# A change to a kernel

A Trainium2 kernel in Tile. Each change is traced through the code before it is run; then its result is given, and at the end why.

## The inputs

From the reference program:

~~~python
D_MODEL = 2048
BATCH = 1
SEQ = 256
DEPTH = 2
DEC_BATCH = 8
DEC_SEQ = 4
PAST_LEN = 2048
PAGE_SIZE = 128
N_META = 16
CONV_K = 4
CHUNK = 64
MIX_W = D_MODEL
GROUP_W = MIX_W // 4
N_HEADS_GRP = 4
HEAD_V = GROUP_W // N_HEADS_GRP
DN_DK = HEAD_V
GLA_DK = HEAD_V // 2
RET_DK = HEAD_V // 2
GLA_RANK = 16
GLA_TAU = 16
LRU_BLOCKS = N_HEADS_GRP
LRU_C = 8
ROPE_BASE = 10000.0
EPS = 1e-6
DN_QKV_W = 3 * N_HEADS_GRP * DN_DK
IN_SIZES = (DN_QKV_W, N_HEADS_GRP, N_HEADS_GRP, GROUP_W,
            N_HEADS_GRP * GLA_DK, N_HEADS_GRP * GLA_DK, GROUP_W, GLA_RANK,
            N_HEADS_GRP * RET_DK, N_HEADS_GRP * RET_DK, GROUP_W, MIX_W)
IN_W = sum(IN_SIZES)
kernel_name = 'hymba_delta_lru_gla_retention_step'
~~~

The reference program's inputs, by name, type and shape:

~~~text
x_prompt: float32 [1, 256, 2048]
x_sample: float32 [8, 4, 2048]
state_delta: float32 [2, 8, 4, 128, 128]
state_delta_conv: float32 [2, 8, 3, 1536]
state_lru: float32 [2, 8, 512]
state_lru_conv: float32 [2, 8, 3, 512]
state_gla: float32 [2, 8, 4, 64, 128]
state_ret: float32 [2, 8, 4, 64, 128]
meta_tokens: float32 [16, 2048]
norm_w: float32 [2, 2048]
w_in: float32 [2, 2048, 6168]
conv_a: float32 [2, 4, 1536]
a_log: float32 [2, 4]
dt_bias: float32 [2, 4]
norm_a: float32 [2, 128]
conv_b: float32 [2, 4, 512]
conv_b_bias: float32 [2, 512]
lru_wa: float32 [2, 4, 128, 128]
lru_ba: float32 [2, 512]
lru_wx: float32 [2, 4, 128, 128]
lru_bx: float32 [2, 512]
lru_lambda: float32 [2, 512]
gla_w2: float32 [2, 16, 256]
gla_b2: float32 [2, 256]
norm_c: float32 [2, 128]
w_out: float32 [2, 2048, 2048]
final_norm: float32 [2048]
~~~

## The kernel

This version passes the check below. Parts that the changes do not touch are left out, as marked.

~~~python
import math
from contextlib import ExitStack
import numpy as np
import concourse.bass as bass
import concourse.tile as tile
from concourse import mybir
from concourse._compat import with_exitstack
F32 = mybir.dt.float32
F32R = mybir.dt.float32r
U8 = mybir.dt.uint8
AF = mybir.ActivationFunctionType
ALU = mybir.AluOpType
PSUM = bass.MemoryType.PSUM
DRAM = bass.MemoryType.DRAM
L = 2
T = 304
TP = 272
KT = 16
NM = 16
NIN = 49
CH = [(0, 128), (128, 128), (256, 48)]
LEVELS = [64, 32, 16, 8, 4, 2, 1]
LN = {64: 256, 32: 256, 16: 256, 8: 272, 4: 272, 2: 304, 1: 304}
MLEV = [16, 8, 4, 2, 1]
def tile_order():
    o = [("small", 0)]
    def mat(m):
        for p in range(2):
            o.extend([(m + "q", p), (m + "k", p), (m + "v", 2 * p), (m + "v", 2 * p + 1)])
# ... lines 30 to 38 left out
KU = 4
HB = 4
RB = 4
NH = KT // KU
NW = 18
NN = 18
NS9 = 5
KEEP = 6
LATE = 19
RETIRE = 32
BACKLOG = 2
QUEUE = 2.5
MARGIN = 0.25
SLACK = 0.4
SLICED = ("levm", "cst", "par", "bufs", "cvo", "o", "xs")
BIG = ("xh", "xl", "xf")
FT = 4
SPARE = 6
GATES = [4, 5, 6, 7, 0, 1, 8, 9, 10, 11, 12, 13, 14, 15, 2, 3]
ORDER = tile_order()
def columns(kind, i):
    if kind == "conv":
        return (128 * i if i < 12 else 1544 + 128 * (i - 12)), 128
    base = {"gq": 2056, "gk": 2312, "gv": 2568, "rq": 3096, "rk": 3352, "rv": 3608, "gate": 4120}[kind]
    return base + 128 * i, 128
PC = {}
_n = 0
for _l in range(L):
    for _k, _w in (("nw", 16), ("cva", 48), ("cvb", 16), ("cbb", 4), ("lba", 4), ("lbx", 4), ("lam", 4),
                   ("na", 1), ("nc", 1), ("glb", 2), ("al", 1), ("dtb", 1)):
        PC[_k, _l] = _n
        _n += _w
PC["fn"] = _n
NPAR = _n + 16
CC = {}
# ... lines 74 to 78 left out
NCST = _n
def seq_of(c, j):
    if c < 2:
        return 0, j
    return (0, j) if j < 16 else (1 + (j - 16) // 4, (j - 16) % 4)
def slot(u, j):
    if j < 16:
        return 32 * (j // 4) + 16 * u + 8 + j % 4
    b, t = (j - 16) // 4, (j - 16) % 4
    return 32 * (b % 4) + 16 * u + 4 * (b // 4) + t
def constants():
    f = np.float32
    c = np.zeros((128, NCST), f)
    def put(name, a):
        c[:, CC[name]:CC[name] + a.shape[1]] = a
    put("id", np.eye(128, dtype=f))
    mask = np.full((128, T), -1e30, f)
    diag = np.zeros((128, T), f)
    lev = np.zeros((128, len(MLEV), T), f)
    lg = np.log(f(1.0) - f(2.0) ** (f(-5.0) - np.arange(4, dtype=f))).astype(f)
    D = np.zeros((128, 4, T), f)
    FS = np.zeros((128, 2, T), f)
    TS = np.zeros((128, 3, 4), f)
# ... lines 102 to 139 left out
        for dst, src, n in ((0, 0, 4), (32, 4, 4), (64, 8, 16)):
# ... lines 141 to 144 left out
    pos = np.concatenate([np.arange(TP), np.tile(2048 + np.arange(4), 8)]).astype(f)
# ... lines 146 to 149 left out
    ret = np.stack([np.concatenate([rot, FS[:, p], D[:, 2 * p], D[:, 2 * p + 1]], 1) for p in range(2)])
# ... lines 151 to 160 left out
class Clocks:
    def __init__(self):
        self.t = dict.fromkeys("PAVGSD", 0.0)
        self.wrote, self.read, self.slot = {}, {}, {}
        self.ready = 0.0
        self.last = ""
    @property
    def pe(self):
        return self.t["P"]
    def key(self, ap):
        n = ap.tensor.name
        n = self.slot.get(n, n)
        if n.split("_")[0] in BIG:
            return n, ap.offset % (KT * T) // T
        return (n, ap.offset) if n.split("_")[0] in SLICED else n
    def seen(self, table, k, kind="-"):
        end, by = table.get(k, (0.0, kind))
        return end if by == kind else end + 0.1
    def free(self, ap):
        k = self.key(ap)
        return max(self.seen(self.wrote, k), self.seen(self.read, k))
    def settled(self, ap):
        return self.seen(self.wrote, self.key(ap)) + SLACK <= self.pe
    def op(self, kind, cost, outs, ins):
# ... lines 185 to 204 left out
        self.ready = max(self.ready, end + MARGIN)
def size(ap):
    n = 1
    for s in ap.shape[1:]:
        n *= s
    return n
def price(kind, name, n, ap, cols):
    if kind == "P":
        rate = 0.0009 if name == "transpose" else 0.00167 if cols is None else 0.000425
# ... lines 214 to 227 left out
class Engine:
    def __init__(self, real, kind, clocks):
        self.real, self.kind, self.clocks = real, kind, clocks
    def __getattr__(self, name):
        f = getattr(self.real, name)
        def call(*a, **k):
            r = f(*a, **k)
            aps = [x for x in a if hasattr(x, "tensor")]
            out = k["out"] if "out" in k else aps.pop(0)
            ins = aps + [v for q, v in k.items() if q != "out" and hasattr(v, "tensor")]
            cols = None if self.kind == "P" else sum(size(x) == 1 for x in ins)
            if self.kind == "P" and ins[0].dtype == F32R:
                cols = 1
            self.clocks.op(self.kind, price(self.kind, name, size(out), out, cols), [out], ins)
            return r
        return call
class Threads:
    def __init__(self, clocks):
        self.live, self.clocks = [], clocks
    def add(self, g, first=False):
        t = [g, self.clocks.ready]
        self.live.insert(0, t) if first else self.live.append(t)
    def poll(self, slack=BACKLOG):
        c = self.clocks
        for t in list(self.live):
            if t[1] > c.pe or max(c.t["A"], c.t["V"]) > c.pe + slack or c.t["S"] > c.pe + QUEUE:
                continue
            c.ready = 0.0
            try:
                next(t[0])
                t[1] = c.ready
            except StopIteration:
                self.live.remove(t)
    def idle(self):
        self.clocks.t["P"] += 0.2
        self.poll()
@with_exitstack
def trunk(ctx: ExitStack, tc: tile.TileContext, I, O):
    nc = tc.nc
    clk = Clocks()
    pe, act, dve, pool, sp = (Engine(e, k, clk) for e, k in ((nc.tensor, "P"), (nc.scalar, "A"), (nc.vector, "V"),
                                                             (nc.gpsimd, "G"), (nc.sync, "S")))
    mul, add, sub = ALU.mult, ALU.add, ALU.subtract
    table = [None]
    SETS = {AF.Exp: ("natural_log_exp_and_others",), AF.Ln: ("natural_log_exp_and_others",),
            AF.Silu: ("silu_and_others",), AF.Sigmoid: ("sigmoid_and_others",),
            AF.Tanh: ("sigmoid_and_others", "silu_and_others")}
    def tables(func):
        want = SETS.get(func)
        if want and table[0] not in want:
            nc.scalar.preload_act_table_set(want[0])
            clk.t["A"] += 1.3
            table[0] = want[0]
    def activ(out, in_, func, **kw):
        tables(func)
        act.activation(out, in_, func, **kw)
    def fetch(out, in_):
        sp.dma_start(out=out, in_=in_)
    def store(out, in_):
        r = clk.ready
        sp.dma_start(out=out, in_=in_)
        clk.ready = r
    def settled(*bs):
        while not all(clk.settled(b) for b in bs):
            yield
    one = ctx.enter_context(tc.tile_pool(name="one", bufs=1))
    wp = ctx.enter_context(tc.tile_pool(name="wp", bufs=3))
    two = ctx.enter_context(tc.tile_pool(name="two", bufs=2))
    pm = ctx.enter_context(tc.tile_pool(name="pm", bufs=2, space=PSUM))
    pb = ctx.enter_context(tc.tile_pool(name="pb", bufs=3, space=PSUM))
    dr = ctx.enter_context(tc.tile_pool(name="dr", bufs=1, space=DRAM))
    ctx.enter_context(tc.manual_schedule())
    cst = one.tile([128, NCST], F32, name="cst")
    par = one.tile([128, NPAR], F32, name="par")
    levm = one.tile([128, len(MLEV), T], U8, name="levm")
    ones = one.tile([128, 128], F32, name="ones")
    eps = one.tile([128, 4], F32, name="eps")
    def C(name, a=0, n=1):
        return cst[:, CC[name] + a:CC[name] + a + n]
    def PA(name, l, a=0, n=1):
        k = PC[name, l] if (name, l) in PC else PC[name]
        return par[:, k + a:k + a + n]
    ident = C("id", 0, 128)
    xh = one.tile([128, KT, T], F32R, name="xh", tag="xh")
    xl = one.tile([128, KT, T], F32R, name="xl")
    rstd = one.tile([128, T], F32, name="rstd")
    ssq = one.tile([128, T], F32, name="ssq")
    bufs = one.tile([128, 16, 24], F32, name="bufs")
    cvo = one.tile([128, 16, 27], F32, name="cvo")
    lst = one.tile([128, L, 4, 8], F32, name="lst")
    lso = one.tile([128, 4, 9], F32, name="lso")
    w2 = one.tile([128, L, 256], F32, name="w2")
    col = one.tile([128, 4, 3, 4], F32, name="col")
    rowt = one.tile([128, T], F32, name="rowt")
    coef = one.tile([128, 1], F32, name="coef")
    nlam = one.tile([128, 8], F32, name="nlam")
    glP = [one.tile([128, T], F32, name=f"glP{p}") for p in range(2)]
    zpad = [one.tile([128, 384], F32, name=f"z{i}") for i in range(2)]
    lx = {k: one.tile([128, 384], F32, name=f"lx{k}") for k in "de"}
    ktb = one.tile([112, 128], F32, name="ktb")
    vtb = one.tile([112, 128], F32, name="vtb")
    els = one.tile([128, 12], F32, name="els")
    tsb = one.tile([128, 4], F32, name="tsb")
    o_dram = dr.tile([128, KT, T], F32, name="o_dram")
    xs_dram = dr.tile([128, KT, T], F32, name="xs_dram")
    scr_rows = [dr.tile([8, T], F32, name=f"rows{l}") for l in range(L)]
    def place(i, dtype):
        return one.tile([128, T], dtype, name=f"m{i}", tag=f"m{i}")
# ... lines 336 to 338 left out
    wides = [[0.0, one.tile([128, 384], F32, name=f"g{i}")] for i in range(NW)]
    narrows = [[0.0, one.tile([128, T], F32, name=f"n{i}")] for i in range(NN)]
    spare, lent = [], {}
    S9s = [[0.0, one.tile([128, 9, 128], F32, name=f"s9_{i}")] for i in range(NS9)]
    at = {"e": 0}
    def lend(old):
        spare.clear()
        lent.clear()
        for i in range(2 * KT):
            b = place(i, F32)
            lent[id(b)] = i // 2
            spare.append([max([clk.pe] + [clk.free(t) for t in old]), b])
    def ripe(q):
        return [x for x in q if x[0] <= clk.pe]
    def choose(wide):
        w = ripe(wides)
        if wide:
            return wides, w
        m = [x for x in ripe(spare) if lent[id(x[1])] >= at["e"] - RETIRE]
        n = ripe(narrows)
        if m and (at["e"] < LATE or not n):
            return spare, sorted(m, key=lambda x: -lent[id(x[1])])
        return (narrows, n) if n else (wides, w if len(w) > KEEP else [])
    def take(n=1, wide=False):
        r = []
        while len(r) < n:
            q, c = choose(wide)
            if c:
                q.remove(c[0])
                r.append(c[0][1])
            else:
                yield
        return r if n > 1 else r[0]
    def take_now(wide=False):
        for _ in range(600):
            q, c = choose(wide)
            if c:
                q.remove(c[0])
                return c[0][1]
            bg.idle()
        raise RuntimeError("no buffer")
    def give(*bs):
        for b in bs:
            q = spare if id(b) in lent else wides if b.shape[1] == 384 else narrows
            q.append([clk.free(b), b])
    def claim(kt):
        i = GATES.index(kt)
        bs = [x for x in ripe(spare) if lent[id(x[1])] == i]
        if len(bs) < 2:
            return False
        for x in bs:
            spare.remove(x)
        mh[kt], ml[kt] = place(2 * i, F32R), place(2 * i + 1, F32R)
        return True
    def take9():
        while not ripe(S9s):
            yield
        x = min(ripe(S9s), key=lambda x: x[0])
        S9s.remove(x)
        return x[1]
    def give9(*bs):
        S9s.extend([clk.free(b), b] for b in bs)
    turn = {}
    def spin(t, tag, n):
        turn[tag] = (turn.get(tag, -1) + 1) % n
        clk.slot[t.tensor.name] = f"{tag}{turn[tag]}"
        return t
    def pt(tag):
        return spin(pb.tile([128, 512], F32, tag=tag, name=tag), tag, 3)
    def pmain():
        return spin(pm.tile([128, 512], F32, tag="main", name="main"), "main", 2)
    units = []
    for l in range(L):
        for ph, n in (("in", NIN), ("out", KT)):
            units += [(l, ph, e, q) for e in range(n) for q in range(NH) if ph == "out" or e or q == 0]
    units[:FT * NH + 1] = [(0, "in", e, q) for q in range(NH) for e in range(1, FT + 1)] + units[:1]
    raws, his, los = {}, {}, {}
    def load(u):
        if u >= len(units):
            return
        l, ph, e, q = units[u]
        raws[u] = spin(wp.tile([128, KU, 128], F32, tag="raw", name="raw", bufs=RB), "raw", RB)
        if ph == "in" and e == 0:
            store(raws[u], I["w_small"][l])
        else:
            store(raws[u], (I["w_in"][l, e - 1] if ph == "in" else I["w_out"][l, e])[:, KU * q:KU * q + KU, :])
    def split(u):
        if u >= len(units):
            return
        r = raws.pop(u)
        if units[u][1] == "in" and units[u][2] == 0:
            his[u] = los[u] = r
            return
        his[u] = spin(wp.tile([128, KU, 128], F32R, tag="hi", name="hi", bufs=HB), "hi", HB)
        los[u] = spin(wp.tile([128, KU, 128], F32R, tag="lo", name="lo", bufs=HB), "lo", HB)
        activ(his[u], r, AF.Copy)
        dve.tensor_sub(los[u], r, his[u].bitcast(F32))
    bg = Threads(clk)
    got = {}
    def need(*keys):
        while not all(k in got and (not hasattr(got[k], "tensor") or clk.settled(got[k])) for k in keys):
            yield
    def x_piece(l, kt, x):
        x_split(l, kt, x)
        squares(kt, x)
    def x_split(l, kt, x):
        nw = PA("nw", l, kt)
        activ(xh[:, kt, :], x, AF.Copy, scale=nw)
        dve.scalar_tensor_tensor(xl[:, kt, :], x, nw, xh[:, kt, :].bitcast(F32), op0=mul, op1=sub)
    def squares(kt, x, sq=None, last=False):
        a = ssq[:, T - x.shape[-1]:]
        if kt == 0:
            activ(a, x, AF.Square)
        else:
            if sq is None:
                sq = spin(two.tile([128, T], F32, tag="sq", name="sq"), "sq", 2)
            sq = sq[:, T - x.shape[-1]:]
            activ(sq, x, AF.Square)
            if last:
                return sq
            pool.tensor_add(a, a, sq)
    def finish_rstd(c0=0, more=None):
        ps = pt("e")
        r = rstd[:, c0:]
        pe.matmul(ps[:, c0:T], ones, ssq[:, c0:], start=True, stop=more is None)
        if more is not None:
            pe.matmul(ps[:, c0:T], ones, more, start=False, stop=True)
        activ(r, ps[:, c0:T], AF.Ln, scale=1.0 / 2048, bias=eps[:, 0:1])
        activ(r, r, AF.Exp, scale=-0.5)
    def seqs(t):
        return t[:, 275:331].rearrange("p (b s) -> p b s", s=7)
    def fours(t):
        return t[:, TP:T].rearrange("p (b s) -> p b s", s=4)
    def evac_conv(l, i, ps):
        ct = spin(two.tile([128, 332], F32, tag="ct", name="ct", bufs=3), "ct", 3)
        out = take_now()
        sv = seqs(ct)
        pool.memset(ct[:, 0:3], 0.0)
        pool.tensor_copy(out=sv[:, :, 0:3], in_=bufs[:, i, :].rearrange("p (b s) -> p b s", s=3))
        dve.tensor_mul(ct[:, 3:275], ps[:, 0:TP], rstd[:, 0:TP])
        dve.tensor_mul(sv[:, :, 3:7], fours(ps), fours(rstd))
        pool.tensor_copy(out=cvo[:, i, 0:3], in_=ct[:, 272:275])
        pool.tensor_copy(out=cvo[:, i, 3:27].rearrange("p (b s) -> p b s", s=3), in_=sv[:, :, 4:7])
        bg.add(conv_taps(l, i, ct, out), first=True)
    def conv_taps(l, i, ct, out):
        yield
        sv = seqs(ct)
        acc = spin(two.tile([128, 332], F32, tag="acc", name="acc"), "acc", 2)
# ... lines 487 to 499 left out
    def evac_plain(key, ps, scale=None, c0=0):
        t = take_now(key[0] in ("gk", "rk"))
        if scale is None:
            dve.tensor_mul(t[:, c0:T], ps[:, c0:T], rstd[:, c0:])
        else:
            dve.scalar_tensor_tensor(t[:, :T], ps[:, :T], scale, rstd, op0=mul, op1=mul)
        got[key] = t
    def rows_thread(l):
# ... lines 508 to 516 left out
        R = slice(0, 64)
# ... lines 518 to 529 left out
        dve.tensor_scalar(a[R, :T], a[R, :T], coef[R, 0:1], None, op0=mul)
        dve.tensor_tensor_scan(rowt[0:4, :], C("rm", 0, T)[0:4], a[0:4, :T], 0.0, op0=mul, op1=add)
        yield
        v = fours(rowt[0:4])
        dve.tensor_sub(b[0:4, 0:32].rearrange("p (b s) -> p b s", s=4),
                       v[:, :, 3:4].to_broadcast([4, 8, 4]), v)
        activ(rowt[32:36, :], a[32:36, :T], AF.Copy)
        for c0, n in ((0, 128), (128, 128), (256, 16)):
            activ(rowt[64:68, c0:c0 + n], rowt[0:4, c0:c0 + n], AF.Identity, scale=-1.0,
                  bias=rowt[0:4, c0 + n - 1:c0 + n])
        yield
        activ(rowt[64:68, TP:T], b[0:4, 0:32], AF.Copy)
        yield
        store(scr_rows[l][0:4, :], rowt[0:4, :])
        store(scr_rows[l][4:8, :], rowt[32:36, :])
        yield
        ps = pt("e")
        for c, (c0, n) in enumerate(CH):
            pe.transpose(ps[:n, 128 * c:128 * c + 96], rowt[0:96, c0:c0 + n], ident[0:96, 0:96])
        for c, (c0, n) in enumerate(CH):
            q = lambda k: ps[:n, 128 * c + 32 * k:128 * c + 32 * k + 4]
# ... lines 551 to 577 left out
    def stash(l, kt, o):
        if at["e"] > RETIRE and len(ripe(narrows)) >= SPARE:
            got["o", l, kt] = o
        else:
            store(o_dram[:, kt, :], o[:, :T])
            give(o)
            got["o", l, kt] = None
    def spots(x, u, rows, src):
        x = x[rows].rearrange("p (j g w) -> p j g w", j=3, g=4)
        src = src[rows, 256:304].rearrange("p (j g t) -> p j g t", j=3, g=4)
        for j, c in ((0, 8), (1, 0), (2, 4)):
            pool.tensor_copy(out=x[:, j, :, 16 * u + c:16 * u + c + 4], in_=src[:, j])
    def reads(tag, x, S9):
        ps = pt(tag)
        for j in (1, 2, 0):
            for g in range(4):
                pe.matmul(ps[32 * g:32 * g + 32, 0:128], x[:, 128 * j + 32 * g:128 * j + 32 * g + 32],
                          S9[:, 4 * j - 3 + g if j else 0, :], start=j == 1, stop=j == 0)
        return ps[:, 0:128]
    def state_update(tag, lhsT, vm, S9):
        k = lhsT.shape[0]
        for p0, n in ((0, 4), (4, 4), (8, 1)):
            ps = pt(tag)
            pe.matmul(ps[:, :128 * n], lhsT, vm[:k, p0:p0 + n, :], start=True, stop=True)
            dve.tensor_add(S9[:, p0:p0 + n, :], S9[:, p0:p0 + n, :],
                           ps[:, :128 * n].rearrange("p (b v) -> p b v", v=128))
            yield
    def spread(vm, v, rows):
        pool.tensor_mul(vm[:rows], v[:rows, None, :].to_broadcast([rows, 9, 128]),
                        C("m9", 0, 9)[:rows, :, None].to_broadcast([rows, 9, 128]))
    def o_norm(tag, l, kt, ot, sq, wcol, scale, bias, lnscale):
        ps = pt(tag)
        pe.matmul(ps[:, :T], ones, sq[:, :T], start=True, stop=True)
        activ(sq[:, :T], ps[:, :T], AF.Ln, scale=scale, bias=bias)
        activ(sq[:, :T], sq[:, :T], AF.Exp, scale=-0.5, bias=lnscale)
        yield
        if wcol is None:
            dve.tensor_mul(ot[:, :T], ot[:, :T], sq[:, :T])
        else:
            dve.scalar_tensor_tensor(ot[:, :T], ot[:, :T], wcol, sq[:, :T], op0=mul, op1=mul)
        yield from settled(ot)
        stash(l, kt, ot)
    LNC = math.log(128.0 ** -0.5)
    def delta_thread(l, p, tag):
        hs = (2 * p, 2 * p + 1)
        yield from need(("rows", l))
        dk = dr.tile([2, 128, 320], F32, tag="dk", name="dk", bufs=4)
        dx = dr.tile([20, 1024], F32, tag="dx", name="dx", bufs=4)
        K, Q, V, KN, VB, KTL, Eb, AT, qe, egl = ({} for _ in range(10))
        yield from need(*[("conv", l, k + h) for h in hs for k in (0, 4, 8)])
        GB = yield from take(2)
        BB = yield from take(2, True)
        yield from settled(scr_rows[l])
        for h in range(2):
            fetch(GB[h][:, :T], scr_rows[l][hs[h]:hs[h] + 1, :].to_broadcast([128, T]))
            fetch(BB[h][:, :T], scr_rows[l][4 + hs[h]:5 + hs[h], :].to_broadcast([128, T]))
            for d, k in ((K, 4), (Q, 0), (V, 8)):
                d[h] = got.pop(("conv", l, k + hs[h]))
                activ(d[h][:, :T], d[h][:, :T], AF.Silu)
            yield
        KN = dict(enumerate((yield from take(2, True))))
# ... lines 639 to 646 left out
            activ(s[h][:, :T], s[h][:, :T], AF.Exp, scale=-0.5)
            pool.memset(KN[h][:, T:384], 0.0)
            yield
        for h in range(2):
            dve.tensor_mul(KN[h][:, :T], K[h][:, :T], s[h][:, :T])
            give(K[h], s[h])
            qe[h] = yield from take()
            activ(qe[h][:, :T], GB[h][:, :T], AF.Exp)
            activ(BB[h][:, :T], BB[h][:, :T], AF.Exp)
            pool.tensor_add(GB[h][:, :T], GB[h][:, :T], C("mask", 0, T))
            yield
        for h in range(2):
            for src, d, k in ((V, VB, 1), (KN, KTL, 3)):
                d[h] = yield from take(1, True)
                ps = pt(tag)
                for c, (c0, n) in enumerate(CH):
                    pe.transpose(ps[:n, 128 * c:128 * c + 128], src[h][:, c0:c0 + n], ident)
                for c, (c0, n) in enumerate(CH):
                    activ(d[h][:n, 128 * c:128 * c + 128], ps[:n, 128 * c:128 * c + 128], AF.Copy,
                          scale=col[:n, k, c, hs[h]:hs[h] + 1])
                if src is V:
                    give(V[h])
                yield
            egl[h] = one.tile([128, 11], F32, tag=f"egl{p}{h}", name="egl")
# ... lines 671 to 674 left out
            for c, (c0, n) in enumerate(CH):
                activ(e[:, c0:c0 + n], GB[h][:, c0:c0 + n], AF.Exp, bias=col[:, 0, c, hs[h]:hs[h] + 1])
            give(GB[h])
            yield
            pool.tensor_mul(BB[h][:, :T], BB[h][:, :T], e[:, :T])
            pool.memset(BB[h][:, T:320], 0.0)
            AT[h] = e
            yield
        BM = BB
        for h in range(2):
            ps1, ps2 = pt(tag), pt(tag)
            for c, (c0, n) in enumerate(CH):
                k = KN[h][:, 128 * c:128 * c + 128]
                pe.matmul(ps1[:, c0:c0 + n], k, KN[h][:, c0:c0 + n], start=True, stop=True)
                pe.matmul(ps2[:, c0:c0 + n], k, Q[h][:, c0:c0 + n], start=True, stop=True)
            dve.tensor_mul(BM[h][:, :T], ps1[:, :T], BM[h][:, :T])
            dve.tensor_mul(AT[h][:, :T], ps2[:, :T], AT[h][:, :T])
            activ(Q[h][:, :T], Q[h][:, :T], AF.Square)
            yield from settled(BM[h])
            store(dk[h], BM[h][:, :320])
        yield from settled(dk[0], dk[1])
        yield
        big = []
        for _ in range(3):
            big.append((yield from take9()))
        fl = [t.rearrange("p a b -> p (a b)") for t in big]
        bk = fl[0][0:80, :1024].rearrange("p (j i) -> p j i", i=32)
        xk = fl[1][0:80, :256].rearrange("p (m i) -> p m i", i=32)
        tk = fl[2][0:80, :256]
        for h in range(2):
            for c in range(3):
                na = 4 if c < 2 else 2
                src = dk[h]
                ap = bass.AP(tensor=src.tensor, offset=src.offset + 128 * c,
                             ap=[[32 * 320 + 32, na], [320, 32], [1, 32]])
                p0 = 10 * h + 4 * c
                sp.dma_start(out=bk[p0:p0 + na], in_=ap)
            clk.ready = 0.0
            yield
        sp.dma_start(out=fl[1][0:80, :256], in_=I["xid"])
        yield
        for r in range(1, 4):
            sp.dma_start(out=fl[0][20 * r:20 * r + 20, :1024], in_=fl[0][0:20, :1024])
        yield
        for j in range(31):
            n, m = 31 - j, j // 4 + 1
            tv = tk[:, :n * m].rearrange("p (m i) -> p m i", m=m)
            pool.tensor_mul(tv, bk[:, j:j + 1, j + 1:32].to_broadcast([80, m, n]),
                            xk[:, 0:m, j:j + 1].to_broadcast([80, m, n]))
            pool.tensor_sub(xk[:, 0:m, j + 1:32], xk[:, 0:m, j + 1:32], tv)
            if j % 3 == 2:
                yield
        yield from settled(fl[1])
        src = dx[0:20]
        for r in range(4):
            store(bass.AP(tensor=src.tensor, offset=src.offset + 32 * r, ap=[[1024, 20], [128, 8], [1, 32]]),
                  xk[20 * r:20 * r + 20])
        give9(*big)
        XB = yield from take(1, True)
        yield from settled(dx)
        xb = XB[:, :192].rearrange("p (h c i) -> p h c i", h=2, c=3)
        xt = XB[:, 192:384].rearrange("p (h c i) -> p h c i", h=2, c=3)
        pool.memset(XB[64:128, 0:192], 0.0)
        for h in range(2):
            src = dx[10 * h:10 * h + 10]
            sp.dma_start(out=xb[:, h, 0:2, :], in_=bass.AP(tensor=src.tensor, offset=src.offset,
                                                          ap=[[32, 128], [4096, 2], [1, 32]]))
            sp.dma_start(out=xb[0:64, h, 2, :], in_=bass.AP(tensor=src.tensor, offset=src.offset + 8192,
                                                            ap=[[32, 64], [1, 32]]))
        UF = dict(enumerate((yield from take(2, True))))
        MS = yield from take(1, True)
        X6 = yield from take()
        x6 = X6[:, :256].rearrange("p (h c i) -> p h c i", h=2, c=2)
        for h in range(2):
            pool.memset(UF[h], 0.0)
        pool.memset(X6[0:64, 0:256], 0.0)
        uf = {h: UF[h].rearrange("p (c i) -> p c i", c=3) for h in range(2)}
        yield
        dve.transpose(out=XB[:, 192:384], in_=XB[:, 0:192])
        for h in range(2):
            for a in range(4):
                nch = 3 if a < 2 else 2
                pool.tensor_copy(out=uf[h][32 * a:32 * a + 32, 0:nch, 32 * a:32 * a + 32],
                                 in_=xb[32 * a:32 * a + 32, h, 0:nch, :])
        yield
        activ(x6[0:32, :, :, 0:32], xt[0:32, :, 0:2, :], AF.Copy)
        activ(x6[32:64, :, :, 32:64], xt[32:64, :, 0:2, :], AF.Copy)
        bm = lambda h, a, b, c, n: BM[h][a:a + n, 128 * c + b:128 * c + b + n]
        ms = MS[:, :128].rearrange("p (h c i) -> p h c i", h=2, c=2)
        ms2 = MS[:, 128:384].rearrange("p (h c i) -> p h c i", h=2, c=2)
# ... lines 765 to 789 left out
        activ(ms2[64:128], va[64:128], AF.Copy)
        give(*BM)
        yield
        pa = pt(tag)
# ... lines 794 to 796 left out
        for h in range(2):
            activ(uf[h][0:64, 0:2, 64:128], va[0:64, h], AF.Copy, scale=-1.0)
        give(MS, XB, X6)
        VN, SS, S9 = {}, {}, {}
        for h in range(2):
            VN[h] = yield from take(1, True)
            SS[h] = yield from take()
            S9[h] = yield from take9()
            store(S9[h][:, 1:9, :], I["s_delta"][l, hs[h]])
        yield
        ch = lambda t, c, n=128: t[:n, 128 * c:128 * c + 128]
        ps = pt(tag)
# ... lines 809 to 838 left out
        LQ, SL = {}, {}
# ... lines 840 to 857 left out
        VM = {}
# ... lines 859 to 866 left out
        for h in range(2):
# ... lines 868 to 882 left out
            yield
            yield from o_norm(tag, l, hs[h], sel, lq, PA("na", l), 1e-6, eps[:, 1:2], eps[:, 2:3])
            give(lq)
        for h in range(2):
            yield from state_update(tag, ch(KTL[h], 2, 48), VM[h], S9[h])
            give(KTL[h])
            yield from settled(S9[h])
            store(O["p_delta"][l, hs[h]], S9[h][:, 0, :])
            store(O["s_delta"][l, hs[h]], S9[h][:, 1:9, :])
            give9(VM[h])
            give9(S9[h])
    def lru_thread(l, tag):
        yield from need(*[("conv", l, 12 + n) for n in range(4)])
        wb = yield from take9()
        wlru = wb.rearrange("p a b -> p (a b)")[:, :1024].rearrange("p (n t d) -> p n t d", n=4, t=2)
        fetch(wlru, I["w_lru"][l])
        x = [got.pop(("conv", l, 12 + n)) for n in range(4)]
        activ(nlam[:, 0:4], PA("lam", l, 0, 4), AF.Abs)
        activ(nlam[:, 0:4], nlam[:, 0:4], AF.Exp, scale=-1.0)
# ... lines 902 to 905 left out
        dve.tensor_scalar(nlam[:, 0:4], nlam[:, 0:4], 8.0, None, op0=mul)
        dve.tensor_scalar(nlam[:, 4:8], nlam[:, 0:4], -1.0, None, op0=mul)
        r, i, t = {}, {}, {}
        yield
        for n in range(4):
            r[n], i[n] = yield from take(2)
            ps1, ps2 = pt(tag), pt(tag)
            pe.matmul(ps1[:, :T], wlru[:, n, 0], x[n][:, :T], start=True, stop=True)
            pe.matmul(ps2[:, :T], wlru[:, n, 1], x[n][:, :T], start=True, stop=True)
            activ(r[n][:, :T], ps1[:, :T], AF.Sigmoid, bias=PA("lba", l, n))
            activ(i[n][:, :T], ps2[:, :T], AF.Sigmoid, bias=PA("lbx", l, n))
            if n:
                pool.tensor_mul(x[n - 1][:, :T], x[n - 1][:, :T], i[n - 1][:, :T])
            yield
        give9(wb)
        pool.tensor_mul(x[3][:, :T], x[3][:, :T], i[3][:, :T])
        yield
# ... lines 923 to 956 left out
        for n in range(4):
            pool.tensor_copy(out=lso[:, n, :], in_=t[n][:, 271:304:4])
            yield from settled(t[n])
            stash(l, 4 + n, t[n])
        yield
        store(O["lru"][l], lso)
    def pair_thread(l, p, m, tag):
        if m == "g":
            yield from need(("glP", l))
        yield from need((m + "q", l, p))
        if m == "r":
            tab = yield from take(2)
            tb = yield from take9()
            tq = tb.rearrange("p a b -> p (a b)")
            store(tq[:, :3 * T], I["ret"][p][:, :3 * T])
            for h in range(2):
                store(tab[h][:, :T], I["ret"][p][:, (3 + h) * T:(4 + h) * T])
            cos, sin, fs = (tq[:, k * T:k * T + T] for k in range(3))
        yield from need((m + "k", l, p))
        if m == "r":
            sw = yield from take(2)
            for t, s in zip((got["rq", l, p], got["rk", l, p]), sw):
                for b in range(0, 128, 32):
                    sp.dma_start(out=s[b:b + 32, :T], in_=t[b ^ 32:(b ^ 32) + 32, :T])
                clk.ready = 0.0
                yield
            yield from settled(*sw)
            yield
        yield from need((m + "v", l, 2 * p), (m + "v", l, 2 * p + 1))
        Q, K = got.pop((m + "q", l, p)), got.pop((m + "k", l, p))
        V = [got.pop((m + "v", l, 2 * p + h)) for h in range(2)]
        S9 = yield from take9()
        store(S9[:, 1:9, :], I["s_gla" if m == "g" else "s_ret"][l, p])
        qe = yield from take()
        kt = (yield from take()) if m == "g" else None
        AT = yield from take(2)
        VT = yield from take(2, True)
        if m == "g":
            P_ = glP[p]
            activ(qe[:, :T], P_, AF.Exp, scale=-1.0 / 16)
            dve.tensor_scalar(els[:, 0:2], P_[:, 127:256:128], -1.0 / 16, None, op0=mul)
            dve.tensor_scalar(els[:, 2:11], P_[:, 271:304:4], -1.0 / 16, None, op0=mul)
            dve.tensor_sub(fours(kt), fours(P_), fours(P_)[:, :, 3:4].to_broadcast([128, 8, 4]))
            pool.memset(K[:, T:384], 0.0)
            yield
# ... lines 1002 to 1036 left out
        else:
            D = yield from take()
            E = yield from take()
# ... lines 1040 to 1055 left out
            def gram(k):
                s = LEVELS[k]
                n = LN[s]
                Z = zpad[k % 2]
# ... lines 1060 to 1097 left out
        KTL = yield from take()
        ps, ps2 = pt(tag), pt(tag)
        src = kt if m == "g" else K
# ... lines 1101 to 1123 left out
        SS = yield from take()
# ... lines 1125 to 1165 left out
        give(sq, sel, SS, qe, *VT)
        yield from state_update(tag, ktb, vm, S9)
        nm = "gla" if m == "g" else "ret"
        yield from settled(S9)
        store(O["p_" + nm][l, p], S9[:, 0, :])
        store(O["s_" + nm][l, p], S9[:, 1:9, :])
        give9(vm)
        give9(S9)
    def skip(l):
        return NM if l == L - 1 else 0
    def gate_thread(l):
        c0 = skip(l)
        for k0 in range(0, KT, 2):
            ks = GATES[k0:k0 + 2]
            for kt in ks:
                while at["e"] < RETIRE or not claim(kt):
                    yield
            os_ = {}
            for kt in ks:
                yield from need(("o", l, kt))
                os_[kt] = got.pop(("o", l, kt))
                if os_[kt] is None:
                    os_[kt] = yield from take()
                    yield from settled(o_dram[:, kt, :])
                    fetch(os_[kt][:, :T], o_dram[:, kt, :])
            yield from need(*[("gate", l, kt) for kt in ks])
            gs = {kt: got.pop(("gate", l, kt)) for kt in ks}
            for kt in ks:
                activ(gs[kt][:, c0:T], gs[kt][:, c0:T], AF.Silu)
            yield
            for kt in ks:
                pool.tensor_mul(gs[kt][:, c0:T], gs[kt][:, c0:T], os_[kt][:, c0:T])
            yield
            for kt in ks:
                activ(mh[kt][:, c0:], gs[kt][:, c0:T], AF.Copy)
            yield
            for kt in ks:
                dve.tensor_sub(ml[kt][:, c0:], gs[kt][:, c0:T], mh[kt][:, c0:].bitcast(F32))
                give(gs[kt], os_[kt])
                got["m", l, kt] = 1
    def level_masks():
        yield from need(("conv", 0, 5))
        for k in range(len(MLEV)):
            b = yield from take()
            fetch(b[:, :T], I["lev"][:, k, :])
            yield
            pool.tensor_copy(out=levm[:, k, :], in_=b[:, :T])
            give(b)
            yield
    def mixers(l):
        if l:
            lend([*mh.values(), *ml.values()])
        def chain():
            yield from rows_thread(l)
            for m in "gr":
                for p in range(2):
                    yield from pair_thread(l, p, m, "e")
        def deltas():
            for p in range(2):
                yield from delta_thread(l, p, "d")
        bg.add(gate_thread(l))
        bg.add(deltas())
        bg.add(chain())
        bg.add(lru_thread(l, "e"))
    nc.scalar.preload_act_table_set("silu_and_others")
    table[0] = "silu_and_others"
    def load_x(k, n):
        for j in range(k, k + n):
            store(xin[j], I["x"][:, j, :])
    load_x(0, 1)
    store(par, I["par"])
    load(0)
    load_x(1, 1)
    load_x(2, 2)
    for u in range(1, RB):
        load(u)
    load_x(KU, KU)
    for t, v in ((ones, 1.0), (eps[:, 0:1], 1e-6), (eps[:, 1:2], 1e-12),
                 (eps[:, 2:3], LNC), (eps[:, 3:4], 1e-37), (rowt, 0.0), (col, 0.0),
                 (lx["d"], 0.0), (lx["e"], 0.0), (ktb, 0.0),
                 (vtb, 0.0), (zpad[0], 0.0), (zpad[1], 0.0)):
        pool.memset(t, v)
    for kt in range(KU):
        x_split(0, kt, xin[kt])
        if kt < HB - 1:
            split(kt)
            load(kt + RB)
    for kt in range(KU):
        squares(kt, xin[kt], sqs[kt % 6])
    def begin(u):
        kt = KU + u
        if kt < KT:
            x_split(0, kt, xin[kt])
        split(u + HB - 1)
        load(u + HB - 1 + RB)
        if kt < KT:
            squares(kt, xin[kt], sqs[kt % 6])
        if u % KU == 0 and u < 2 * KU:
            load_x(2 * KU + u, KU)
        if u == 5:
            store(cst, I["cst"])
            store(bufs, I["bufs"][0])
            store(lst, I["s_lru"])
            store(w2[64:80], I["w2"])
            store(tsb[64:112, :], I["cst"][0:48, CC["TS"] + 8:CC["TS"] + 12])
        if kt == KT:
            lend(xin + sqs)
            bg.add(level_masks())
    ys, xres, main, normed, xf = [], {}, {}, set(), None
    def evac_out(l, e, ps, xf):
        xb = xres.pop(e)
        xr = xb[:, skip(l):T]
        dve.tensor_add(xr, ps[:, skip(l):T], xr)
        if l == 0:
            store(xs_dram[:, e, :], xr)
            x_piece(1, e, xr)
            give(xb)
        else:
            ys.append(squares(e, xr, last=e == KT - 1))
            dve.tensor_scalar(xf[:, e, NM:], xr, PA("fn", 0, e), None, op0=mul)
            give(xb)
    for u, (l, ph, e, q) in enumerate(units):
        if u <= KT - KU:
            begin(u)
        else:
            split(u + HB - 1)
            load(u + HB - 1 + RB)
        if ph == "in" and q == 0:
            if u == 0 or units[u - 1][0] < l:
                mixers(l)
            at["e"] = e
        if ph == "out" and q == 0:
# ... lines 1298 to 1300 left out
            if e == 0 and l == L - 1:
                xf = one.tile([128, KT, T], F32, name="xf", tag="xh")
            if e == 0:
                while not all(("m", l, k) in got for k in range(KT)):
                    bg.idle()
            for k in ((0, 1) if e == 0 else (e + 1,)):
# ... lines 1307 to 1361 left out
OUTS = {"y": (128, KT, T - NM), "p_delta": (L, 4, 128, 128), "s_delta": (L, 4, 128, 8, 128),
        "cv": (L, 128, 16, 27), "lru": (L, 128, 4, 9), "p_gla": (L, 2, 128, 128), "s_gla": (L, 2, 128, 8, 128),
        "p_ret": (L, 2, 128, 128), "s_ret": (L, 2, 128, 8, 128)}
def pack(i):
# ... lines 1366 to 1384 left out
    p = np.zeros((128, NPAR), f)
    def put(name, l, a):
        k = PC[name, l] if (name, l) in PC else PC[name]
        p[:a.shape[0], k:k + a.shape[1]] = a
# ... lines 1389 to 1401 left out
    xid = np.zeros((4, 20, 8, 32), f)
# ... lines 1403 to 1417 left out
def unpack(r):
    y = r["y"].transpose(2, 1, 0).reshape(288, 2048)
    cv = r["cv"].reshape(L, 128, 16, 9, 3).transpose(0, 3, 4, 2, 1).reshape(L, 9, 3, 2048)
    lru = r["lru"].transpose(0, 3, 2, 1).reshape(L, 9, 512)
    mat = lambda a: a.reshape(L, 4, -1, 8, 128).transpose(0, 3, 1, 2, 4)
    pm = lambda a: a.reshape(L, 1, 4, -1, 128)
    out = (y[None, 0:256], y[256:].reshape(8, 4, 2048),
           pm(r["p_delta"]), cv[:, 0:1, :, :1536], lru[:, 0:1], cv[:, 0:1, :, 1536:], pm(r["p_gla"]), pm(r["p_ret"]),
           mat(r["s_delta"]), cv[:, 1:, :, :1536], lru[:, 1:], cv[:, 1:, :, 1536:], mat(r["s_gla"]), mat(r["s_ret"]))
    return tuple(np.ascontiguousarray(a) for a in out)
def kernel(**inputs):
# ... lines 1429 to 1433 left out
    I = {k: nc.dram_tensor(f"in_{k}_dram", v.shape, mybir.dt.from_np(v.dtype), kind="ExternalInput").ap()
         for k, v in packed.items()}
    O = {k: nc.dram_tensor(f"out_{k}_dram", s, F32, kind="ExternalOutput").ap() for k, s in OUTS.items()}
# ... lines 1437 to 1441 left out
~~~

## The check

Each version is built for the chip and then run in the instruction-level simulator with its race detector on. The run must end, and the outputs must be finite and agree with the reference within bounds. A version can fail by a data race, a semaphore race, a deadlock, NaN or inf, wrong values, a read of memory that it has not written, or a refusal by the build. The simulator fills memory that was never written with NaN and refuses most reads of bytes that still belong to an earlier tile. Tile gives a tile its slot at its first write; tiles of one tag take their slots in the order in which the code first writes them, while other ready work may be reordered; a deadlock over slots is found when the kernel is built.

## Change 1, to the kernel above

~~~diff
--- before.py
+++ after.py
@@ -48,7 +48,7 @@
 RETIRE = 32
 BACKLOG = 2
 QUEUE = 2.5
-MARGIN = 0.25
+MARGIN = 0.1
 SLACK = 0.4
 SLICED = ("levm", "cst", "par", "bufs", "cvo", "o", "xs")
 BIG = ("xh", "xl", "xf")
@@ -250,7 +250,7 @@
     def poll(self, slack=BACKLOG):
         c = self.clocks
         for t in list(self.live):
-            if t[1] > c.pe or max(c.t["A"], c.t["V"]) > c.pe + slack or c.t["S"] > c.pe + QUEUE:
+            if t[1] > c.pe or max(c.t["A"], c.t["V"]) > c.pe + slack:
                 continue
             c.ready = 0.0
             try:
@@ -281,12 +281,17 @@
     def activ(out, in_, func, **kw):
         tables(func)
         act.activation(out, in_, func, **kw)
-    def fetch(out, in_):
-        sp.dma_start(out=out, in_=in_)
     def store(out, in_):
         r = clk.ready
         sp.dma_start(out=out, in_=in_)
         clk.ready = r
+    def put(out, in_):
+        r = clk.ready
+        while clk.t["S"] > clk.pe + QUEUE:
+            clk.ready = 0.0
+            yield
+        clk.ready = max(clk.ready, r)
+        store(out, in_)
     def settled(*bs):
         while not all(clk.settled(b) for b in bs):
             yield
@@ -412,7 +417,7 @@
         for ph, n in (("in", NIN), ("out", KT)):
             units += [(l, ph, e, q) for e in range(n) for q in range(NH) if ph == "out" or e or q == 0]
     units[:FT * NH + 1] = [(0, "in", e, q) for q in range(NH) for e in range(1, FT + 1)] + units[:1]
-    raws, his, los = {}, {}, {}
+    raws, wholes, his, los = {}, {}, {}, {}
     def load(u):
         if u >= len(units):
             return
@@ -432,7 +437,10 @@
         his[u] = spin(wp.tile([128, KU, 128], F32R, tag="hi", name="hi", bufs=HB), "hi", HB)
         los[u] = spin(wp.tile([128, KU, 128], F32R, tag="lo", name="lo", bufs=HB), "lo", HB)
         activ(his[u], r, AF.Copy)
-        dve.tensor_sub(los[u], r, his[u].bitcast(F32))
+        wholes[u] = r
+    def low(u):
+        if u in wholes:
+            dve.tensor_sub(los[u], wholes.pop(u), his[u].bitcast(F32))
     bg = Threads(clk)
     got = {}
     def need(*keys):
@@ -540,8 +548,8 @@
         yield
         activ(rowt[64:68, TP:T], b[0:4, 0:32], AF.Copy)
         yield
-        store(scr_rows[l][0:4, :], rowt[0:4, :])
-        store(scr_rows[l][4:8, :], rowt[32:36, :])
+        yield from put(scr_rows[l][0:4, :], rowt[0:4, :])
+        yield from put(scr_rows[l][4:8, :], rowt[32:36, :])
         yield
         ps = pt("e")
         for c, (c0, n) in enumerate(CH):
@@ -579,7 +587,7 @@
         if at["e"] > RETIRE and len(ripe(narrows)) >= SPARE:
             got["o", l, kt] = o
         else:
-            store(o_dram[:, kt, :], o[:, :T])
+            yield from put(o_dram[:, kt, :], o[:, :T])
             give(o)
             got["o", l, kt] = None
     def spots(x, u, rows, src):
@@ -616,7 +624,7 @@
         else:
             dve.scalar_tensor_tensor(ot[:, :T], ot[:, :T], wcol, sq[:, :T], op0=mul, op1=mul)
         yield from settled(ot)
-        stash(l, kt, ot)
+        yield from stash(l, kt, ot)
     LNC = math.log(128.0 ** -0.5)
     def delta_thread(l, p, tag):
         hs = (2 * p, 2 * p + 1)
@@ -629,8 +637,8 @@
         BB = yield from take(2, True)
         yield from settled(scr_rows[l])
         for h in range(2):
-            fetch(GB[h][:, :T], scr_rows[l][hs[h]:hs[h] + 1, :].to_broadcast([128, T]))
-            fetch(BB[h][:, :T], scr_rows[l][4 + hs[h]:5 + hs[h], :].to_broadcast([128, T]))
+            yield from put(GB[h][:, :T], scr_rows[l][hs[h]:hs[h] + 1, :].to_broadcast([128, T]))
+            yield from put(BB[h][:, :T], scr_rows[l][4 + hs[h]:5 + hs[h], :].to_broadcast([128, T]))
             for d, k in ((K, 4), (Q, 0), (V, 8)):
                 d[h] = got.pop(("conv", l, k + hs[h]))
                 activ(d[h][:, :T], d[h][:, :T], AF.Silu)
@@ -647,6 +655,7 @@
             activ(s[h][:, :T], s[h][:, :T], AF.Exp, scale=-0.5)
             pool.memset(KN[h][:, T:384], 0.0)
             yield
+        yield from settled(*GB, *BB)
         for h in range(2):
             dve.tensor_mul(KN[h][:, :T], K[h][:, :T], s[h][:, :T])
             give(K[h], s[h])
@@ -691,7 +700,7 @@
             dve.tensor_mul(AT[h][:, :T], ps2[:, :T], AT[h][:, :T])
             activ(Q[h][:, :T], Q[h][:, :T], AF.Square)
             yield from settled(BM[h])
-            store(dk[h], BM[h][:, :320])
+            yield from put(dk[h], BM[h][:, :320])
         yield from settled(dk[0], dk[1])
         yield
         big = []
@@ -708,14 +717,12 @@
                 ap = bass.AP(tensor=src.tensor, offset=src.offset + 128 * c,
                              ap=[[32 * 320 + 32, na], [320, 32], [1, 32]])
                 p0 = 10 * h + 4 * c
-                sp.dma_start(out=bk[p0:p0 + na], in_=ap)
-            clk.ready = 0.0
-            yield
-        sp.dma_start(out=fl[1][0:80, :256], in_=I["xid"])
-        yield
+                yield from put(bk[p0:p0 + na], ap)
+        yield from put(fl[1][0:80, :256], I["xid"])
+        yield from settled(fl[0])
         for r in range(1, 4):
-            sp.dma_start(out=fl[0][20 * r:20 * r + 20, :1024], in_=fl[0][0:20, :1024])
-        yield
+            yield from put(fl[0][20 * r:20 * r + 20, :1024], fl[0][0:20, :1024])
+        yield from settled(*fl[:2])
         for j in range(31):
             n, m = 31 - j, j // 4 + 1
             tv = tk[:, :n * m].rearrange("p (m i) -> p m i", m=m)
@@ -727,20 +734,20 @@
         yield from settled(fl[1])
         src = dx[0:20]
         for r in range(4):
-            store(bass.AP(tensor=src.tensor, offset=src.offset + 32 * r, ap=[[1024, 20], [128, 8], [1, 32]]),
-                  xk[20 * r:20 * r + 20])
+            yield from put(bass.AP(tensor=src.tensor, offset=src.offset + 32 * r,
+                                   ap=[[1024, 20], [128, 8], [1, 32]]), xk[20 * r:20 * r + 20])
         give9(*big)
         XB = yield from take(1, True)
+        pool.memset(XB[64:128, 0:192], 0.0)
         yield from settled(dx)
         xb = XB[:, :192].rearrange("p (h c i) -> p h c i", h=2, c=3)
         xt = XB[:, 192:384].rearrange("p (h c i) -> p h c i", h=2, c=3)
-        pool.memset(XB[64:128, 0:192], 0.0)
         for h in range(2):
             src = dx[10 * h:10 * h + 10]
-            sp.dma_start(out=xb[:, h, 0:2, :], in_=bass.AP(tensor=src.tensor, offset=src.offset,
-                                                          ap=[[32, 128], [4096, 2], [1, 32]]))
-            sp.dma_start(out=xb[0:64, h, 2, :], in_=bass.AP(tensor=src.tensor, offset=src.offset + 8192,
-                                                            ap=[[32, 64], [1, 32]]))
+            yield from put(xb[:, h, 0:2, :], bass.AP(tensor=src.tensor, offset=src.offset,
+                                                     ap=[[32, 128], [4096, 2], [1, 32]]))
+            yield from put(xb[0:64, h, 2, :], bass.AP(tensor=src.tensor, offset=src.offset + 8192,
+                                                      ap=[[32, 64], [1, 32]]))
         UF = dict(enumerate((yield from take(2, True))))
         MS = yield from take(1, True)
         X6 = yield from take()
@@ -749,7 +756,7 @@
             pool.memset(UF[h], 0.0)
         pool.memset(X6[0:64, 0:256], 0.0)
         uf = {h: UF[h].rearrange("p (c i) -> p c i", c=3) for h in range(2)}
-        yield
+        yield from settled(XB)
         dve.transpose(out=XB[:, 192:384], in_=XB[:, 0:192])
         for h in range(2):
             for a in range(4):
@@ -802,7 +809,7 @@
             VN[h] = yield from take(1, True)
             SS[h] = yield from take()
             S9[h] = yield from take9()
-            store(S9[h][:, 1:9, :], I["s_delta"][l, hs[h]])
+            yield from put(S9[h][:, 1:9, :], I["s_delta"][l, hs[h]])
         yield
         ch = lambda t, c, n=128: t[:n, 128 * c:128 * c + 128]
         ps = pt(tag)
@@ -887,15 +894,15 @@
             yield from state_update(tag, ch(KTL[h], 2, 48), VM[h], S9[h])
             give(KTL[h])
             yield from settled(S9[h])
-            store(O["p_delta"][l, hs[h]], S9[h][:, 0, :])
-            store(O["s_delta"][l, hs[h]], S9[h][:, 1:9, :])
+            yield from put(O["p_delta"][l, hs[h]], S9[h][:, 0, :])
+            yield from put(O["s_delta"][l, hs[h]], S9[h][:, 1:9, :])
             give9(VM[h])
             give9(S9[h])
     def lru_thread(l, tag):
         yield from need(*[("conv", l, 12 + n) for n in range(4)])
         wb = yield from take9()
         wlru = wb.rearrange("p a b -> p (a b)")[:, :1024].rearrange("p (n t d) -> p n t d", n=4, t=2)
-        fetch(wlru, I["w_lru"][l])
+        yield from put(wlru, I["w_lru"][l])
         x = [got.pop(("conv", l, 12 + n)) for n in range(4)]
         activ(nlam[:, 0:4], PA("lam", l, 0, 4), AF.Abs)
         activ(nlam[:, 0:4], nlam[:, 0:4], AF.Exp, scale=-1.0)
@@ -906,7 +913,7 @@
         dve.tensor_scalar(nlam[:, 0:4], nlam[:, 0:4], 8.0, None, op0=mul)
         dve.tensor_scalar(nlam[:, 4:8], nlam[:, 0:4], -1.0, None, op0=mul)
         r, i, t = {}, {}, {}
-        yield
+        yield from settled(wb)
         for n in range(4):
             r[n], i[n] = yield from take(2)
             ps1, ps2 = pt(tag), pt(tag)
@@ -957,9 +964,9 @@
         for n in range(4):
             pool.tensor_copy(out=lso[:, n, :], in_=t[n][:, 271:304:4])
             yield from settled(t[n])
-            stash(l, 4 + n, t[n])
-        yield
-        store(O["lru"][l], lso)
+            yield from stash(l, 4 + n, t[n])
+        yield
+        yield from put(O["lru"][l], lso)
     def pair_thread(l, p, m, tag):
         if m == "g":
             yield from need(("glP", l))
@@ -968,25 +975,23 @@
             tab = yield from take(2)
             tb = yield from take9()
             tq = tb.rearrange("p a b -> p (a b)")
-            store(tq[:, :3 * T], I["ret"][p][:, :3 * T])
+            yield from put(tq[:, :3 * T], I["ret"][p][:, :3 * T])
             for h in range(2):
-                store(tab[h][:, :T], I["ret"][p][:, (3 + h) * T:(4 + h) * T])
+                yield from put(tab[h][:, :T], I["ret"][p][:, (3 + h) * T:(4 + h) * T])
             cos, sin, fs = (tq[:, k * T:k * T + T] for k in range(3))
         yield from need((m + "k", l, p))
         if m == "r":
             sw = yield from take(2)
             for t, s in zip((got["rq", l, p], got["rk", l, p]), sw):
                 for b in range(0, 128, 32):
-                    sp.dma_start(out=s[b:b + 32, :T], in_=t[b ^ 32:(b ^ 32) + 32, :T])
-                clk.ready = 0.0
-                yield
+                    yield from put(s[b:b + 32, :T], t[b ^ 32:(b ^ 32) + 32, :T])
             yield from settled(*sw)
             yield
         yield from need((m + "v", l, 2 * p), (m + "v", l, 2 * p + 1))
         Q, K = got.pop((m + "q", l, p)), got.pop((m + "k", l, p))
         V = [got.pop((m + "v", l, 2 * p + h)) for h in range(2)]
         S9 = yield from take9()
-        store(S9[:, 1:9, :], I["s_gla" if m == "g" else "s_ret"][l, p])
+        yield from put(S9[:, 1:9, :], I["s_gla" if m == "g" else "s_ret"][l, p])
         qe = yield from take()
         kt = (yield from take()) if m == "g" else None
         AT = yield from take(2)
@@ -1167,8 +1172,8 @@
         yield from state_update(tag, ktb, vm, S9)
         nm = "gla" if m == "g" else "ret"
         yield from settled(S9)
-        store(O["p_" + nm][l, p], S9[:, 0, :])
-        store(O["s_" + nm][l, p], S9[:, 1:9, :])
+        yield from put(O["p_" + nm][l, p], S9[:, 0, :])
+        yield from put(O["s_" + nm][l, p], S9[:, 1:9, :])
         give9(vm)
         give9(S9)
     def skip(l):
@@ -1187,12 +1192,12 @@
                 if os_[kt] is None:
                     os_[kt] = yield from take()
                     yield from settled(o_dram[:, kt, :])
-                    fetch(os_[kt][:, :T], o_dram[:, kt, :])
+                    yield from put(os_[kt][:, :T], o_dram[:, kt, :])
             yield from need(*[("gate", l, kt) for kt in ks])
             gs = {kt: got.pop(("gate", l, kt)) for kt in ks}
             for kt in ks:
                 activ(gs[kt][:, c0:T], gs[kt][:, c0:T], AF.Silu)
-            yield
+            yield from settled(*os_.values(), *gs.values())
             for kt in ks:
                 pool.tensor_mul(gs[kt][:, c0:T], gs[kt][:, c0:T], os_[kt][:, c0:T])
             yield
@@ -1207,8 +1212,8 @@
         yield from need(("conv", 0, 5))
         for k in range(len(MLEV)):
             b = yield from take()
-            fetch(b[:, :T], I["lev"][:, k, :])
-            yield
+            yield from put(b[:, :T], I["lev"][:, k, :])
+            yield from settled(b)
             pool.tensor_copy(out=levm[:, k, :], in_=b[:, :T])
             give(b)
             yield
@@ -1249,6 +1254,8 @@
         x_split(0, kt, xin[kt])
         if kt < HB - 1:
             split(kt)
+            if kt < HB - 2:
+                low(kt)
             load(kt + RB)
     for kt in range(KU):
         squares(kt, xin[kt], sqs[kt % 6])
@@ -1256,6 +1263,7 @@
         kt = KU + u
         if kt < KT:
             x_split(0, kt, xin[kt])
+        low(u + HB - 2)
         split(u + HB - 1)
         load(u + HB - 1 + RB)
         if kt < KT:
@@ -1288,6 +1296,7 @@
         if u <= KT - KU:
             begin(u)
         else:
+            low(u + HB - 2)
             split(u + HB - 1)
             load(u + HB - 1 + RB)
         if ph == "in" and q == 0:
~~~

### Trace

1. The hunks, in order.
- `MARGIN` 0.25 to 0.1: the clock model's `ready`.
- `poll` drops the `c.t["S"]` gate.
- `fetch` goes; the generator `put` waits on the queue clock, then calls `store`.
- New dict `wholes`; `split` parks `r` there; `low` emits the `tensor_sub` into `los[u]`. Tags "raw" (RB = 4), "hi" and "lo" (HB = 4).
- `rows_thread`: two `put`s with `rowt` as source.
- `stash` becomes a generator; callers in `o_norm` and `lru_thread` use `yield from`.
- `delta_thread`: DMAs on `GB`, `BB`, `dk`, `bk`, `fl`, `dx`, `xb`, `S9` become `put`; new `settled` waits; the `XB` memset moves up.
- `lru_thread`, `pair_thread`, `gate_thread`, `level_masks`: `put` and `settled` on `wlru`, `lso`, `tq`, `tab`, `sw`, `S9`, `os_`, `b`.
- Prologue: `low(kt)` for `kt < 2`.
- `begin` and main loop: `low(u + HB - 2)` before `split`.

2. Does every `los[u]` get written before its matmul? The prologue calls `low(0)`, `low(1)`. Trip u calls `low(u + 2)`: trip 0 gives `low(2)`, trip 100 gives `low(102)`. `split(k)` runs at trip k − 3, `low(k)` at trip k − 2, the matmuls of unit k at trip k. The last unit N − 1 is lowered at trip N − 3; later calls miss `wholes` and do nothing. The small unit is index 16 (`units[:17]` holds 16 units, then `units[:1]`); `split(16)` returns before `wholes` is set, and `low(16)` is a no-op. The matmul lines, 1307 to 1361, are left out. Coverage is complete, and "lo" tiles are still first written in unit order.

3. What happens to the "raw" slots? `load(u)` allocates `wp.tile(..., tag="raw", bufs=RB)`, four slots, and writes it at once with `store` on the sync queue. A slot is released after all accessors of its tile. Before the change, `split(k)` emitted both readers of raw k, then `load(k + 4)` took its slot.
Prologue now: `load(0)` to `load(3)` fill four slots.
- kt = 0: `split(0)`, `low(0)`, `load(4)`: raw 0 fully read earlier.
- kt = 1: `split(1)`, `low(1)`, `load(5)`: likewise.
- kt = 2: `split(2)`, no `low`, `load(6)`. Live tiles are raw 2, 3, 4, 5. Raw 2 still awaits `low(2)`; raw 3, 4, 5 are not yet split.
So `load(6)` stands in code order ahead of the last reader of any slot it could take.

4. Steady state. Trip u: `low(u + 2)`, `split(u + 3)`, `load(u + 7)`. At trip 0, `load(7)` needs a slot while raw 3 (reader `low(3)` at trip 1), 4, 5, 6 are live. At trip 100, `load(107)` waits for `low(103)` of trip 101. Every load waits for a vector instruction emitted one trip later. Since each `raw` is a distinct tile, `low(k)` cannot read bytes of raw k + 4: the release depends on all accessors. The question is whether the sync queue, held at `load(k + 4)`, and the vector queue, which must reach `low(k)`, form a cycle. The kernel runs under `tc.manual_schedule()` and paces emission by a per-engine clock, so each queue is traced in code order.

5. The prologue case. Between `load(6)` and `low(2)` the vector queue holds `x_split(0, 3, xin[3])` and, in `begin(0)`, `x_split(0, 4, xin[4])`. Their inputs come from `load_x(2, 2)` and `load_x(KU, KU)`, both issued before `load(6)`. `low(2)` itself needs `his[2]` and raw 2, both earlier. No cycle here.

6. Trips 0 to 12. After `load(7)`, `begin(0)` issues `load_x(8, 4)`, behind the held load. `low(3)` in `begin(1)` follows `x_split(0, 5, xin[5])`, loaded earlier, so it runs and releases the queue. `begin(4)`: `x_split(0, 8)` precedes `low(6)`, which `load(10)` of trip 3 needs. `xin[8]` was issued at trip 0, ahead of `load(10)`: closed. `load_x(12, 4)` follows `load(11)` at trip 4; `xin[12]` is read at trip 8, ahead of `low(10)`, which `load(14)` of trip 7 needs; the x loads stand ahead of `load(14)`. At trip 5, `store(cst, ...)`, `bufs`, `lst`, `w2`, `tsb` queue behind `load(12)`, which needs `low(8)` of trip 6. A vector instruction of trip 5 that depends on those would close a cycle; the first evacuation belongs to q = 3, trip 12 onward. These trips hold.

7. From trip 12 on, background work is emitted between `load(u + 7)` and `low(u + 3)`. A cycle needs a DMA issued after `load(u + 7)` and a vector instruction in the same trip that depends on it. In ordinary polling a `settled` wait with `SLACK` 0.4 tends to push the consumer to a later trip, though `put` itself does not yield when the queue is short.

8. One trip is long. At `ph == "out"`, `e == 0`, `q == 0`:
`while not all(("m", l, k) in got for k in range(KT)): bg.idle()`.
This loop runs after that trip's `load(u + 7)` and before `low(u + 3)`. Each `idle` advances `t["P"]` by 0.2 and polls all threads. `got["m", l, kt] = 1` is set right after `dve.tensor_sub(ml[kt]...)`. `GATES` ends in 2, 3, the heads of the second `delta_thread`, and the last gate projections arrive only in the final "in" tiles. Anything unfinished there is emitted inside this trip: in `gate_thread`, `put(os_[kt], o_dram[:, kt, :])`, then `pool.tensor_mul(gs, gs, os_)`, the copy into `mh`, the vector `tensor_sub` into `ml`; in `delta_thread`, the `put` into `xb` followed by `dve.transpose(out=XB[:, 192:384], ...)`, or the `put` into `S9` followed by `dve.tensor_add` in `state_update`. Each such DMA sits behind `load(u + 7)`; that load waits for `low(u + 3)`; `low(u + 3)` sits behind the vector instruction that needs the DMA. That is a closed cycle. `take_now` also spins in `bg.idle()` within a trip and opens the same window. `give(xb)` and `xres` refills add DMAs whose lines are left out.

9. Remaining hunks. `put` ends once `pe` advances, as do the `settled` waits; `GB`, `BB`, `wb`, `XB`, `b` are all written before them. `stash` holds a `yield from`, so both branches work as generators. `give` always follows the `put` that reads the buffer. The moved memset covers partitions 64 to 127, columns 0 to 192; the DMA into `xb[:, h, 0:2, :]` overwrites part of it later in code order, as before, and chunk 2 stays zero. `lso` and `rowt` are read by `put` after new yields, and their next writers belong to the next layer. Callers of the removed `fetch` in left-out lines cannot be checked.

10. Weighing. No operand, engine or size changes, and values are unchanged wherever the schedule completes. The one structural change is that each raw load precedes, in code order, the release of its slot, with four slots and five tiles wanted. Whether a DMA-to-vector chain lands inside one trip depends on the clock model and on left-out lines, but two layers, 500 or so trips and the idle loops of step 8 give it many chances. The forecast is a deadlock over the "raw" slots, found at build; a pass would need every such chain to straddle a `low` call.

Verdict before the run: it deadlocks (chance of passing: 27 in 100).

### Result

The version deadlocked.

~~~text
DeadlockException: Deadlock detected!
Tile raw_5819 (needed by I-5820, InstDMACopy from kernel.py::234) is waiting for a slot of tag 'raw' (without tag= or offset=, a tile's tag is its name) of pool 'wp' (bufs=4); all of that tag's slots are held by raw_5727, raw_5751, raw_5770, raw_5796.
If the tiles on a line above must be live at the same time, raise bufs= for their tag or give some of them another tag.
  line 1446, in kernel: with tile.TileContext(nc) as tc:
~~~

## Trying a fix

Step 4 found it: `raw_5819` is the load of unit u + 7, and `raw_5727` is unit u + 3, whose `low` follows one trip later. Each load needs its slot's last reader ahead of it; moving loads back one unit supplies that without more SBUF.

~~~diff
--- before.py
+++ after.py
@@ -1257,5 +1257,5 @@
             if kt < HB - 2:
                 low(kt)
-            load(kt + RB)
+                load(kt + RB)
     for kt in range(KU):
         squares(kt, xin[kt], sqs[kt % 6])
@@ -1266,5 +1266,5 @@
         low(u + HB - 2)
         split(u + HB - 1)
-        load(u + HB - 1 + RB)
+        load(u + HB - 2 + RB)
         if kt < KT:
             squares(kt, xin[kt], sqs[kt % 6])
@@ -1299,5 +1299,5 @@
             low(u + HB - 2)
             split(u + HB - 1)
-            load(u + HB - 1 + RB)
+            load(u + HB - 2 + RB)
         if ph == "in" and q == 0:
             if u == 0 or units[u - 1][0] < l:
~~~

Trip u now loads unit u + 6 after `low(u + 2)`, the last reader of that slot; the prologue loads units 4 and 5, so none is skipped. No space is added. The small unit keeps its raw tile until its own matmuls, so the load four units on still precedes that release, as it did in the passing version, now by one trip less. Shifted pacing could expose another cycle there. A pass is likelier. Chance of passing: 77 in 100.

The patched version passed the check.

The patch cures the fault without extra SBUF and gives up one unit of load lead; the patched version was not run on a chip. "Each load needs its slot's last reader ahead of it" is too strict: `load(20)`, now in trip 14, still precedes trip 16's matmuls on raw 16, and `load(261)`, now in trip 255, precedes trip 257's matmuls on raw 257. For these two loads the try's "after `low(u + 2)`, the last reader of that slot" is false as well; the reason that no cycle closes there rests on left-out lines, and only the run shows it. Which engine order closed the cycle stays unshown.

## Why change 1 failed

Under `tc.manual_schedule()`, a load that takes a rotating slot should stand behind the slot's last reader in code order, unless nothing that this reader waits for, directly or through other engines, is the load or stands behind it in its queue. The rule comes from Tile's release, which depends on all accessors, and from the load holding its queue, under `tc.manual_schedule()`, until that release. Before the change both readers in `split(k)` preceded `load(k + 4)`; the small units were the exception, and there no cycle closed. From `k` = 2 on, the change moved the vector reader, now in `low(k)`, behind that load.

On a chip. The build stops while the instructions are being ordered, so no program exists and nothing reaches a chip.

The trace in hindsight. Steps 3 and 4 decided it, by the order of load and last reader. Both overlook the small units: step 3's "`split(k)` emitted both readers of raw k" and step 4's "Every load waits for a vector instruction emitted one trip later" are false for raw 16 and raw 257, whose readers are the matmuls of trips 16 and 257, three trips after `load(20)` and `load(261)`. Step 2 names only the first of the two.

Step 7's "a vector instruction in the same trip" is too narrow for `load(20)` and `load(261)`: `low(16)` and `low(257)` of the next trip do nothing, so their window stays open longer. Step 8's last sentence is false of `give(xb)`, which only returns the buffer to a list and issues no DMA. Step 10's "each raw load precedes, in code order, the release of its slot" is false for `load(4)` and `load(5)`, as step 3 shows, and it was no change for `load(20)` and `load(261)`.

Step 8's chain through the `bg.idle()` loop is in printed lines, but whether it falls inside that trip rests on left-out lines, among them those of the clock model and of the main loop. Neither the message nor the passing run of the patched version confirms it. The slot deadlock is settled; its trip is not.

To carry over. When a change delays the last reader of a rotating tile, recount the tiles of that tag that are live at the prefetching load. Under `tc.manual_schedule()`, by a shorter prefetch distance or more slots, the load should follow, in code order, the last reader of the slot it takes, unless nothing that this reader waits for, directly or through other engines, is the load or stands behind it in its queue.
